# A change to a kernel

A Trainium2 kernel in Tile. Each change is traced through the code before it is run; then its result is given, and at the end why.

## The inputs

From the reference program:

~~~python
D_MODEL = 1024
BATCH = 1
SEQ = 1024
DEPTH = 2
HEAD_DIM = 64
DSW_GROUPS = ((128, 1), (512, 4), (2048, 16))
DSW_HEADS_PER_GROUP = 4
DSW_HEADS = DSW_HEADS_PER_GROUP * len(DSW_GROUPS)
SB_HEADS = D_MODEL // (4 * HEAD_DIM)
W_A = DSW_HEADS * HEAD_DIM
W_B = SB_HEADS * HEAD_DIM
OUT_A = DSW_HEADS_PER_GROUP * HEAD_DIM
OUT_B = W_B
N_IN = 3 * W_A + 3 * W_B + 2 * D_MODEL
BLOCK = 128
D_FF = 2816
CONV_WIDTH = 3
RMS_EPS = 1e-6
kernel_name = "hybrid_dilated_stickbreaking_gated_block"
_drawn_inputs = setup_inputs
def setup_inputs(seed: int = 0) -> dict:
    key = jax.random.key(seed)
    ks = jax.random.split(key, 12)
    f32 = jnp.float32
    x = jax.random.normal(ks[0], (BATCH, SEQ, D_MODEL), f32)
    norm1 = 1.0 + 0.05 * jax.random.normal(ks[1], (DEPTH, D_MODEL), f32)
    w_in = jax.random.normal(ks[2], (DEPTH, D_MODEL, N_IN), f32) * D_MODEL ** -0.5
    b_gate = 0.01 * jax.random.normal(ks[3], (DEPTH, 2 * D_MODEL), f32)
    w_br = jax.random.normal(ks[4], (DEPTH, OUT_A + OUT_B, D_MODEL), f32) * OUT_A ** -0.5
    w_o = jax.random.normal(ks[5], (DEPTH, D_MODEL, D_MODEL), f32) * D_MODEL ** -0.5
    norm2 = 1.0 + 0.05 * jax.random.normal(ks[6], (DEPTH, D_MODEL), f32)
    w_up = jax.random.normal(ks[7], (DEPTH, D_MODEL, 2 * D_FF), f32) * D_MODEL ** -0.5
    conv_w = jax.random.normal(ks[8], (DEPTH, CONV_WIDTH, D_FF), f32) * CONV_WIDTH ** -0.5
    conv_b = 0.01 * jax.random.normal(ks[9], (DEPTH, D_FF), f32)
    w_down = jax.random.normal(ks[10], (DEPTH, D_FF, D_MODEL), f32) * D_FF ** -0.5
    norm_f = 1.0 + 0.05 * jax.random.normal(ks[11], (D_MODEL,), f32)
    return {"x": x, "norm1": norm1, "w_in": w_in, "b_gate": b_gate, "w_br": w_br, "w_o": w_o,
            "norm2": norm2, "w_up": w_up, "conv_w": conv_w, "conv_b": conv_b, "w_down": w_down,
            "norm_f": norm_f}
def setup_inputs(seed=0):
    import zlib
    import numpy as np
    out = dict(_drawn_inputs(seed))
    spreads = {}
    factors = {'b_gate': 25.687, 'conv_b': 7.577}
    for name, (base, spread) in spreads.items():
        noise = np.random.default_rng([zlib.crc32(name.encode()), seed]).standard_normal(out[name].shape)
        drawn = base * np.exp(spread * noise) if base else spread * noise
        out[name] = __import__('jax').numpy.asarray(drawn.astype(out[name].dtype))
    for name, factor in factors.items():
        out[name] = (out[name] * factor).astype(out[name].dtype)
    return out
~~~

## The kernel

This version passes the check below. Parts that the changes do not touch are left out, as marked.

~~~python
import concourse.bass as bass
import concourse.tile as tile
from concourse import mybir
from concourse._compat import with_exitstack
from concourse.masks import make_identity
F32 = mybir.dt.float32
F32R = mybir.dt.float32r
I32 = mybir.dt.int32
BF16 = mybir.dt.bfloat16
AF = mybir.ActivationFunctionType
ALU = mybir.AluOpType
PSUM = bass.MemoryType.PSUM
DRAM = bass.MemoryType.DRAM
P = 128
T = 1024
D = 1024
KD = D // P
HF = 512
# ... lines 19 to 32 left out
GROUPS = (2, 2, 3, 4)
# ... lines 34 to 46 left out
def trunk_kernel(ctx, tc, x, norm1, w_in, b_gate, w_br, w_o, norm2, w_up, conv_w, conv_b, w_down, norm_f, out, depth=None, probe=None):
# ... lines 48 to 52 left out
    sb = ctx.enter_context(tc.tile_pool(name="sb", bufs=1))
# ... lines 54 to 86 left out
    xs = [dr.tile([P, KD, HF], F32, name=f"xs{n}") for n in range(2)]
    gs = dr.tile([KD, 2, P, 2, HF], F32, name="gs")
    gd = dr.tile([NF // 2, 7, P, 2, HF], F32, name="gd")
# ... lines 90 to 94 left out
    def kept_product(key):
        if key not in first_half_product:
            first_half_product[key] = dr.tile([P, HF], F32, name="q1")
# ... lines 98 to 101 left out
        return sb.tile([P, 512], dtype, tag="pt", bufs=PT, name=name)
    def big(name, dtype=F32):
        return sb.tile([P, 2, T], dtype, tag="e8", bufs=6, name=name)
    def quarter(name, dtype=F32, c=HF):
        return sb.tile([P, 2048 // c, c], dtype, tag="xa", bufs=4, name=name)
    def split(hi, lo, src):
        act.copy(hi, src)
        dve.tensor_tensor(lo, src, f32(hi), ALU.subtract)
    def weights(src, cols, place=None):
# ... lines 111 to 113 left out
        for r in range(0, KD, per):
            raw = sb.tile([P, per, cols], F32, tag="wr", bufs=NRAW, name="w_raw")
# ... lines 116 to 121 left out
            split(hi, lo, raw)
            got += [(hi[:, i, :], lo[:, i, :]) for i in range(per)]
        return got
    def product(o, pairs, first=True, last=True, share=False):
        n = len(pairs)
        quantum = 2 * 512 // o.shape[-1]
        for i, ((lh, ll), (rh, rl)) in enumerate(pairs):
            pe.matmul(o, lh, rh, start=(first and i == 0), stop=False, skip_group_check=share)
# ... lines 130 to 133 left out
    def drive(side, main, ratio, lead=0):
        due = 0.0
        for _ in range(lead):
            next(main, 0)
        for _ in side:
            due += ratio
            while due >= 1.0:
                due -= 1.0
                if next(main, 0) == 0:
# ... lines 143 to 145 left out
    def abreast(*gens):
        gens = list(gens)
        while gens:
            for g in list(gens):
                if next(g, 0) == 0:
# ... lines 151 to 153 left out
    def relay(*units, primed=False):
        if not primed:
            next(units[0])
        for i, u in enumerate(units):
            if i + 1 < len(units):
                next(units[i + 1])
            yield from u
    class Dense:
# ... lines 162 to 177 left out
        def ready(self, unit, most=1):
            while most and unit[3] < (READY if unit[2] else 1):
                next(unit[1])
                unit[3] += 1
                most -= 1
        def at(self, ahead, f):
            self.later.setdefault(self.count + ahead, []).append(f)
# ... lines 185 to 187 left out
        def fetch(self):
            def there(i):
                return i < 16 and {"N11", f"1{i // 8}", f"2{i // 8}", "v1", "v2"} <= self.done
            while self.kq < self.scored + 2 and there(self.kq):
                fetch_kq(self.kq)
                self.at(LEAD, lambda i=self.kq: self.done.add(f"F{i}"))
# ... lines 194 to 203 left out
        def step(self):
            while True:
# ... lines 206 to 220 left out
                word = next(self.now[1], 0)
# ... lines 222 to 226 left out
                elif word == "turn" or not self.now[2]:
# ... lines 228 to 255 left out
    def attend(dense, items):
        late = None
        for i, (name, first, rest, rate, make) in enumerate(items):
            if i == 0:
                dense.until(first)
# ... lines 261 to 269 left out
            for m, (t, p) in enumerate(micro):
                seq.append(t)
                if m == 0 and late:
                    seq.append(late)
                if m >= 1:
                    seq.append(micro[m - 1][1])
# ... lines 276 to 286 left out
            if pending or i + 1 == len(items):
                seq.append(late)
                late = None
            gap = max(1.0, len(seq) * 0.7 / max(1, len(nxt)))
            at = 0.0
            for j, f in enumerate(seq):
                if nxt and j >= at:
                    nxt.pop(0)()
                    at += gap
# ... lines 296 to 314 left out
    def new_h(n):
        H[n] = [
            sb.tile([P, KD, HF], F32R, tag=f"hh{n}", name=f"hh{n}"),
            sb.tile([P, KD, HF], F32R, tag=f"hl{n}", name=f"hl{n}"),
        ]
    X = [None, None]
    def new_x(n):
        X[n] = [quarter(f"x{n}") for _ in range(2)]
    def xc(n, e, sub=slice(0, HF)):
# ... lines 324 to 328 left out
    def x_in(n, h):
        if h == 0:
            X[n] = [None, None]
        X[n][h] = quarter(f"x{n}")
        nc.sync.dma_start(X[n][h], xs[n][:, 4 * h : 4 * h + 4, :])
    ACC = [None, None]
    def norm_add(n, e, first=False, sub=slice(0, HF), adds=None):
        if first:
            ACC[n] = sb.tile([P, HF], F32, tag="ql", bufs=2, name="nrm")
        acc = ACC[n]
        acc = acc[:, sub]
        sq = acc if first else small("sq")[:, sub]
        act.activation(sq, xc(n, e, sub), AF.Square)
        if not first:
            (adds or (dve if e % 3 == 1 else pool)).tensor_tensor(acc, acc, sq, ALU.add)
    def gain_in(n, e, sub=slice(0, HF)):
        x = xc(n, e, sub)
        act.mul(x, x, g1[:, 0, e : e + 1])
    def table(func, after):
        junk = sb.tile([P, 1], F32, tag="junk", name="junk")
        act.activation(junk, after, func, bias=eps[:, 0:1], scale=0.0)
    S, B = {}, {}
    def kept_f32(n, e):
        i = e % 4
        if n == 0 or e < 2:
            if e % 2 == 0:
                B[n, e] = sb.tile([P, 2, HF], F32, **(dict(tag="ot") if n else dict(tag="p4", bufs=4)), name="b_f32")
                B[n, e], B[n, e + 1] = B[n, e][:, 0, :], B[n, e][:, 1, :]
        elif e < 7:
            B[n, e] = small("b_f32")
        else:
            B[n, e] = sb.tile([P, HF], F32, tag="bias", name="b_f32")
        return B[n, e]
    def new_s(t):
        hi, lo = big("t_hi", F32R), big("t_lo", F32R)
        S[t] = [tuple(x.rearrange("p a (b c) -> p (a b) c", c=HF)[:, i, :] for x in (hi, lo)) for i in range(4)]
    def first_sum():
        new_s(3)
        for i in range(4):
            s3 = small("s3")
            dve.tensor_tensor(s3, B[0, 4 + i], B[0, i], ALU.subtract)
            split(*S[3][i], s3)
            yield
    def norm(n, gain, tag, then=None, keep=False):
# ... lines 373 to 389 left out
        for e in range(KD):
            hf = kept_f32(n, e) if keep else small("hf")
# ... lines 392 to 394 left out
            (pool if e % 2 and not (keep and n) else dve).tensor_tensor(lo, hf, f32(hi), ALU.subtract)
            if e < KD - 1:
                yield
    R = {}
# ... lines 399 to 405 left out
    def values_part(vt, w, ms):
        for m in ms:
            o = bank("ps", "v_ps")
            for j in range(2):
# ... lines 410 to 413 left out
                for k in range(KD):
                    hh, hl = h_part(n, k)
                    pairs.append(((hh[:, tok], hl[:, tok]), w[k]))
# ... lines 417 to 422 left out
            dve.tensor_tensor(vv[:, :, :, 64:128], ov, f32(vv[:, :, :, 0:64]), ALU.subtract)
            yield
    def keys_half(kt, w, n):
        o = bank("ps", "k_ps")
        yield from product(o, [(w[k], h_part(n, k)) for k in range(KD)])
        ka, kb = (kt[:, i, n * HF : (n + 1) * HF] for i in range(2))
        act.copy(ka[0:64], o[0:64])
        act.copy(kb[64:128], o[64:128])
        dve.tensor_tensor(ka[64:128], o[0:64], f32(ka[0:64]), ALU.subtract)
        dve.tensor_tensor(kb[0:64], o[64:128], f32(kb[64:128]), ALU.subtract)
        yield
    def queries_half(q, w, n, scale):
        qt, ql = q
        o = bank("ps", "q_ps")
        yield from product(o, [(w[k], h_part(n, k)) for k in range(KD)])
        qa, qb, la, lb = (a[:, i, n * HF : (n + 1) * HF] for a in (qt, ql) for i in range(2))
# ... lines 439 to 441 left out
        dve.scalar_tensor_tensor(la[0:64], o[0:64], scale, f32(qa[0:64]), ALU.mult, ALU.subtract)
        dve.scalar_tensor_tensor(lb[64:128], o[64:128], scale, f32(qb[64:128]), ALU.mult, ALU.subtract)
# ... lines 444 to 480 left out
    def parts(src, n, name):
        hi, lo = small(name + "h", F32R), small(name + "l", F32R)
        with tc.high_priority(offset=AHEAD):
            split(hi[:, :n], lo[:, :n], src[:, :n])
# ... lines 485 to 491 left out
    def stick_item(pr, s, qp):
# ... lines 493 to 518 left out
        def turn(kb):
            tp = bank("t", "sb_t")
            todo = blocks(kb)
            for c, (j, a) in enumerate(todo):
                pe.transpose(tp[:, c * P : c * P + P], rows[a][:, (kb + j) * P : (kb + j + 1) * P], ident)
            shared[kb] = parts(tp, len(todo) * P, "sb")
# ... lines 525 to 546 left out
    def near_item(pr, s):
# ... lines 548 to 550 left out
            R["on"] = sb.tile([P, 2, T], F32, tag="xa", bufs=4, name="on")
        q, k, vt, on, st = R["q0", pr], R["k0", pr], R["v0"], R["on"], R["st0", pr]
        slot = 2 * pr + s
        got, shared = {}, {}
        def score(m):
            if m == 0:
                shared["bias"] = sb.tile([P, 512], F32, tag="bias", name="bias0")
                dve.tensor_scalar(shared["bias"][:, 0:256], base0, SLOPES[slot], None, ALU.mult)
# ... lines 559 to 561 left out
            todo = []
            for j in range(2):
# ... lines 564 to 567 left out
                todo.append((b, c, zz))
            for b, c, zz in todo:
                pp = got[b // 4][:, 256 * (b % 4) + c : 256 * (b % 4) + 256]
                nm = st[:, 0, s, b : b + 1]
                dve.tensor_tensor_reduce(pp, zz, shared["bias"][:, c:256], 1.0, 3e38, ALU.add, ALU.min, nm)
# ... lines 573 to 582 left out
        def apply(i, some, n, first, last):
            if first:
# ... lines 585 to 587 left out
            for kb, bs in some:
                c0, nb = (bs[0] - 4 * n) * P, len(bs) * P
                for p in (0, 1):
                    pe.matmul(
# ... lines 592 to 594 left out
                        start=(first and w == 0 and p == 0),
# ... lines 596 to 599 left out
            if last:
                fold(on[64 * s : 64 * s + 64, pr, n * HF : (n + 1) * HF], o)
# ... lines 602 to 613 left out
        ):
            for i, some in enumerate(sets):
                micro.append(
# ... lines 617 to 634 left out
    def far_item(dense, pr, s, r, share):
        i = 8 * pr + 4 * s + r
        slot = 2 * pr + s
        if s == 0 and r == 0:
            R["st1", pr] = sb.tile([P, 2, 2, 2, 4], F32, tag="st1", bufs=2, name="st1")
            R["ot", pr] = None
# ... lines 641 to 644 left out
                bias = share["bias"] = sb.tile([P, 2, 256], F32, tag="bias", name="bias1")
# ... lines 646 to 674 left out
            pe.transpose(tp[:, 2 * P : 3 * P], pt[:, 384 + 256 * g : 512 + 256 * g], ident)
            shared[g] = parts(tp, 384, "p1")
        def apply(g):
            if r % 2 == 0 and g == 0:
                share["o"] = bank("o", "o1")
            o, oc, vt = share["o"], 256 * (r % 2), R["v", i][:, g]
            for p in (0, 1):
                pe.matmul(o[:, oc : oc + 256], vt[:, 0:P], shared[g][p][:, 0:256], start=(r % 2 == 0 and g == 0 and p == 0), stop=False, skip_group_check=True)
            for p in (0, 1):
                pe.matmul(o[:, oc + P : oc + 256], vt[:, P:256], shared[g][p][:, 256:384], start=False, stop=(r % 2 == 1 and g == 1 and p == 1), skip_group_check=True)
            if g == 1:
                dense.applied = i + 1
            if r % 2 == 1 and g == 1:
                if R["ot", pr] is None:
                    R["ot", pr] = sb.tile([P, T], F32, tag="ot", name="ot")
                fold(R["ot", pr][64 * s : 64 * s + 64, 512 * (r // 2) : 512 * (r // 2) + 512], o)
                if s == 1 and r == 3:
                    join(pr)
        return [score], [(lambda g=g: turn(g), lambda g=g: apply(g)) for g in range(2)]
    def near_stats(pr):
        sn = R["sn", pr] = sb.tile([P, 2, 2, 2, 4], F32, tag="sn", bufs=1, name="sn")
        nc.sync.dma_start(sn.rearrange("j a s n r -> j (a s) n r"), tok_view(dn[pr]))
    def factors(pr):
        sn, st = R["sn", pr], R["st1", pr]
        nat, far_ = (t.rearrange("j a s n r -> j a (s n r)") for t in (sn, st))
        w = sb.tile([P, 6, 16], F32, tag="sw", bufs=1, name="sw")
        f = R["f", pr] = sb.tile([P, 2, 2, 2, 4], F32, tag="sf", bufs=1, name="sf")
        ff = f.rearrange("j a s n r -> j a (s n r)")
        dve.tensor_tensor(w[:, 0, :], nat[:, 0, :], far_[:, 0, :], ALU.min)
        dve.tensor_tensor(w[:, 1, :], w[:, 0, :], nat[:, 0, :], ALU.subtract)
        dve.tensor_tensor(w[:, 2, :], w[:, 0, :], far_[:, 0, :], ALU.subtract)
        act.activation(w[:, 1:3, :], w[:, 1:3, :], AF.Exp)
        dve.tensor_tensor(w[:, 3, :], w[:, 1, :], nat[:, 1, :], ALU.mult)
        dve.tensor_tensor(w[:, 4, :], w[:, 2, :], far_[:, 1, :], ALU.mult)
        dve.tensor_tensor(w[:, 3, :], w[:, 3, :], w[:, 4, :], ALU.add)
        dve.reciprocal(w[:, 5, :], w[:, 3, :])
        dve.tensor_tensor(ff[:, 0, :], w[:, 1, :], w[:, 5, :], ALU.mult)
        dve.tensor_tensor(ff[:, 1, :], w[:, 2, :], w[:, 5, :], ALU.mult)
        R["fx", pr] = []
        for a in range(2):
            fx = sb.tile([P, 2, 4, 2, 64], F32, tag="p4", bufs=4, name="fx")
            for s in range(2):
                pool.tensor_copy(fx[:, :, :, s, :], f[:, a, s, :, :].unsqueeze(3).to_broadcast([P, 2, 4, 64]))
            R["fx", pr].append(fx.rearrange("p n r s c -> p n r (s c)"))
    def join(pr):
        fx, on, ot = R["fx", pr], R["on"], R["ot", pr]
        spread = []
        for n in range(2):
            for a in range(2):
                o = bank("to"[n], "j_ps")
                for r in range(4):
                    pe.matmul(o[:, r * P : (r + 1) * P], fx[a][:, n, r, :], ident, start=True, stop=True, skip_group_check=True)
                spread.append(o.rearrange("p (r j) -> p r j", r=4))
        mine = on[:, pr, :].rearrange("p (n j r) -> p n r j", n=2, r=4)
        other = ot.rearrange("p (r n j) -> p n r j", r=4, n=2)
        for n in range(2):
            t = small("jn").rearrange("p (r j) -> p r j", r=4)
            dve.tensor_tensor(t, other[:, n], spread[2 * n + 1], ALU.mult)
            dve.tensor_tensor(mine[:, n], mine[:, n], spread[2 * n], ALU.mult)
            dve.tensor_tensor(mine[:, n], mine[:, n], t, ALU.add)
    def half(n, k):
        return [(H[n][0][:, 4 * k + i, :], H[n][1][:, 4 * k + i, :]) for i in range(4)]
    def piece(src):
        hi = sb.tile([P, 512], F32R, tag="wh", bufs=4, name="w_hi")
        lo = sb.tile([P, 512], F32R, tag="wl", bufs=4, name="w_lo")
        split(hi, lo, src)
        return hi, lo
    def seven(o, w, b, first, last):
        for i, (rh, rl) in enumerate(b):
            c = slice(i * P, (i + 1) * P)
            pe.matmul(o, w[0][:, c], rh, start=(first and i == 0), stop=False, skip_group_check=True)
            pe.matmul(o, w[0][:, c], rl, start=False, stop=False, skip_group_check=True)
            pe.matmul(o, w[1][:, c], rh, start=False, stop=(last and i == 3), skip_group_check=True)
            if i == 1:
# ... lines 749 to 784 stand in the diff
    def zeros():
        none = sb.tile([P, 4, 256], F32, tag="ot", name="none")
        pool.memset(none, 0.0)
        for pr in range(2):
            for g in range(2):
                nc.sync.dma_start(tk[pr][:, :, 6 * g, :].rearrange("r p c -> p r c"), none)
    def pair(dense, l, offs, tiled, put):
        key = offs[0]
        def view(x, n=None):
            return x.rearrange("p (r j) -> p r j", r=4) if tiled else x
        def grid(o):
            return o.rearrange("p (j r) -> p r j", r=4) if tiled else o
        def ahead():
            w = weights(w_in[l][:, offs[0] : offs[0] + P], P)
            yield
            t, f = small("q1s"), small("rf")
            o = bank("ps", "r_ps")
            yield from product(o, [(w[k], h_part(1, k)) for k in range(4)])
            act.copy(view(t), grid(o))
            nc.sync.dma_start(kept_product(key), t)
            yield
            o = bank("ps", "r_ps")
            yield from product(o, [(w[k], h_part(1, k)) for k in range(4, KD)])
            dve.tensor_tensor(view(f), view(t), grid(o), ALU.add)
            put(0, 1, f, False)
            yield
        return (ahead, *pair_rest(dense, l, offs, put, view, grid, kept_product(key)))
    def pair_rest(dense, l, offs, put, view, grid, kept):
        raw = []
        def load():
            raw.append(sb.tile([P, 4, 512], F32, tag="ql", bufs=2, name="in_a"))
            for c in range(2):
                nc.sync.dma_start(
                    raw[0][:, 2 * c : 2 * c + 2, :].rearrange("p a (k n) -> p (a k) n", n=P),
                    w_in[l][:, offs[c] : offs[c] + P].rearrange("(k p) n -> p k n", p=P),
                )
        def run():
            if not raw:
                assert dense.loads.pop(0) is load
# ... lines 824 to 851 stand in the diff
            dve.tensor_tensor(view(u5), view(u1), grid(pc), ALU.add)
            w4 = piece(a22)
            if dense.loads:
                dense.loads.pop(0)()
            dense.last(0)
            yield "turn"
            yield
            yield from seven(pa, w7, S[3], False, True)
            dve.tensor_tensor(view(u5), view(u5), grid(pa), ALU.add)
            put(1, 0, u5, False)
            yield "turn"
            yield
            yield from seven(pc, w3, half(0, 1), False, True)
            dve.tensor_tensor(view(r2), view(r2), grid(pc), ALU.add)
            put(0, 0, r2, False)
            dense.last(1)
            yield "turn"
            yield
            for word in seven(pa, w4, S[4], False, True):
                yield "turn"
                yield
            dve.tensor_tensor(view(u1), view(u1), grid(pa), ALU.add)
            put(1, 1, u1, False)
            yield
        return run, load
    def pair_kq(dense, l, g, pr):
        off = 256 * g + P * pr
        def put(c, n, x, psum):
            hi = small("kq_h", F32R)
            lo = small("kq_l", F32R) if psum else x.bitcast(F32R)
            hv, lv, xv = (t if t is x and psum else t.rearrange("p (r j) -> p r j", r=4) for t in (hi, lo, x))
            if c:
                act.mul(hv, xv, -SCALE)
                dve.scalar_tensor_tensor(lv, xv, -SCALE, f32(hv), ALU.mult, ALU.subtract)
            else:
                act.copy(hv, xv)
                dve.tensor_tensor(lv, xv, f32(hv), ALU.subtract)
            for src, kind in ((hv, 2), (lv, 1)) if c else ((hv, 3), (lv, 4)):
                there = tk[pr][:, :, 6 * (g - 1) + kind, n * P : (n + 1) * P]
                nc.sync.dma_start(there.rearrange("r p j -> p r j"), f32(src))
            if (c, n) == (1, 1):
                dense.done.add(f"{g}{pr}")
        return pair(dense, l, (OFF_KA + off, OFF_QA + off), True, put)
    def pair_v(dense, l, g):
        def turn(c, n, f):
            tp = bank("s", "v_t")
            for r in range(4):
                pe.transpose(tp[:, r * P : (r + 1) * P], f[:, r * P : (r + 1) * P], ident)
            for r in (0, 2):
                tw = tp[:, r * P : (r + 2) * P].rearrange("p (r h c) -> p r h c", r=2, h=2)
                vv = small("vv", F32R).rearrange("p (r h c) -> p r h c", r=2, h=2)
                act.copy(vv[:, :, :, 0:64], tw)
                dve.tensor_tensor(vv[:, :, :, 64:128], tw, f32(vv[:, :, :, 0:64]), ALU.subtract)
                for h in range(2):
                    there = tv[c][h, r : r + 2, :, g - 1, n * P : (n + 1) * P]
                    nc.sync.dma_start(there.rearrange("r p c -> p r c"), f32(vv[:, :, h, :]))
            if (c, n) == (1, 1):
                dense.done.add(f"v{g}")
        def put(c, n, x, psum):
            f = x
            if psum:
                f = small("vf")
                act.copy(f.rearrange("p (r j) -> p r j", r=4), x)
            dense.at(4, lambda: turn(c, n, f))
        off = OFF_VA + 256 * g
        return pair(dense, l, (off, off + P), True, put)
    def pair_gate(dense, l, e):
        def put(c, n, x, psum):
            t = x
            if psum:
                t = small("gt")
                act.copy(t, x)
            nc.sync.dma_start(gs[e, n, :, c, :], t)
        return pair(dense, l, (OFF_G + e * P, OFF_G + D + e * P), False, put)
# ... lines 926 to 929 left out
        yield from product(o, [(w[k], h_part(n, k)) for k in range(KD)])
# ... lines 931 to 933 left out
    def residual_in():
        for n in range(2):
            for c in range(4):
                xr = sb.tile([P, T], F32, tag="ql", bufs=2, name="xr")
                t0 = n * HF + c * P
# ... lines 939 to 945 left out
    def mixer(l, pending):
        R.clear()
# ... lines 948 to 950 left out
        next(vectors)
# ... lines 952 to 962 left out
        dense.loads = [load for _, _, load in order]
        dense.side = [({"B02"}, zeros)] * (l == 0) + block_sums()
        def kq(name, pr, after, off, scale):
            offk, offq = (OFF_KB, OFF_QB) if name == "b" else (OFF_KA, OFF_QA)
            return [
                (None, after, keys(("k" + name, pr), l, offk + off), False),
                (name + str(pr), after, queries(("q" + name, pr), l, offq + off, scale), False),
            ]
        dense.main = [
            *kq("b", 1, set(), P, SCALE),
            ("v0", set(), values("v0", l, OFF_VA), False),
            *kq("0", 0, {"B07s"}, 0, -SCALE),
            *kq("0", 1, {"B17s"}, P, -SCALE),
            (None, {"N11s"}, vs[1][1](), True),
            *((None, {"N11s"}, kqs[g, 0][1](), True) for g in (1, 2)),
            (None, {"N11s"}, vs[2][1](), True),
            *((None, {"N11s"}, kqs[g, 1][1](), True) for g in (1, 2)),
        ]
        items = []
        for pr in range(2):
            for i in range(8):
                needs = ["b1"] if pr else []
                items.append((f"B{pr}{i}", needs, [], RATE[0], lambda pr=pr, i=i: stick_item(pr, i // 4, i % 4)))
        for pr in range(2):
            for s in range(2):
                items.append((f"N{pr}{s}", [f"0{pr}"], ["v0"], RATE[1], lambda pr=pr, s=s: near_item(pr, s)))
        for pr in range(2):
            share = {}
            for i in range(8):
                if i % 4 == 0:
                    share = {}
                items.append((f"T{pr}{i}", [f"F{8 * pr + i}"], [], RATE[2 + pr], lambda pr=pr, i=i, share=share: far_item(dense, pr, i // 4, i % 4, share)))
        attend(dense, items)
        oh = {}
        def branches():
            ob = sb.tile([P, 2, T], F32, tag="xa", bufs=4, name="ob_in")
            nc.sync.dma_start(ob, obd)
            R["ob"] = ob
        def in_two(nm):
            for src in (R["ob" if nm == "b" else "on"],):
                hi, lo = big("oh_" + nm, F32R), big("ol_" + nm, F32R)
                for n in range(2):
                    for c in range(2):
                        sl = slice(n * HF, (n + 1) * HF)
                        split(hi[:, c, sl], lo[:, c, sl], src[:, c, sl])
                oh[nm] = (hi, lo)
        branches()
        todo = [(n, e0 + i) for e0 in range(0, KD, 2) for n in range(2) for i in range(2)]
        gts, wbs, late = {}, [], []
        def gate_in(i):
            if i < len(todo):
                n, e = todo[i]
                gt = gts[i] = sb.tile([P, 2, HF], F32, tag="p4", bufs=4, name="gin")
                nc.sync.dma_start(gt, gs[e, n])
                for ab in range(2):
                    act.activation(gt[:, ab, :], gt[:, ab, :], AF.Sigmoid, bias=bg[:, 0, ab * KD + e : ab * KD + e + 1])
        def branch_in(i):
            if i < len(todo):
                e, wb = todo[i][1], big("br_w", F32R)
                raw = sb.tile([P, 4, 256], F32, tag="wr", bufs=NRAW, name="br_raw")
                nc.sync.dma_start(raw, w_br[l].rearrange("(k p) n -> p k n", p=P)[:, :, e * P : (e + 2) * P])
                parts_ = [[wb[:, h, 512 * q : 512 * q + 512].rearrange("p (k n) -> p k n", k=2) for h in range(2)] for q in range(2)]
                for q in (1, 0):
                    split(*parts_[q], raw[:, 2 * q : 2 * q + 2, :])
                wbs.append(parts_)
        def merged(n, e, m):
            act.copy(H[n][0][:, e, :], m)
            pool.tensor_tensor(H[n][1][:, e, :], m, f32(H[n][0][:, e, :]), ALU.subtract)
        residual = residual_in() if l == 0 else iter(())
        wo = [wo_chunk(l, n, e) for n in range(2) for e in range(KD)]
        for i in range(3):
            gate_in(i)
        dense.hooks = [lambda: in_two("b"), lambda: branch_in(0)]
        dense.finish()
# ... lines 1037 to 1043 stand in the diff
        seen = {}
        for i, ab in order:
            n, e = todo[i]
            sl = slice(n * HF, (n + 1) * HF)
            if i not in seen:
                if e == 0:
                    new_h(n)
                if i % 4 == 0:
                    wb = wbs.pop(0)
                if l and i in X_AT:
                    x_in(X_AT.index(i) // 2, X_AT.index(i) % 2)
            gt = gts[i]
            ec = slice((e % 2) * P, (e % 2 + 1) * P)
            if "ab"[ab] not in oh:
                in_two("a")
            o = bank("st"[ab], "br_ps")
            (wh, wl), (xh, xl) = wb[ab], oh["ab"[ab]]
            for _ in product(o, [((wh[:, c, ec], wl[:, c, ec]), (xh[:, c, sl], xl[:, c, sl])) for c in range(2)]):
                pass
            with tc.high_priority(offset=AHEAD):
                dve.tensor_tensor(gt[:, ab, :], gt[:, ab, :], o, ALU.mult)
            seen[i] = seen.get(i, 0) + 1
            if seen[i] == 1:
                continue
# ... lines 1068 to 1073 stand in the diff
            if i % 4 == 1:
                branch_in(i + 3)
            next(residual, None)
        merged(*late.pop(0))
        for _ in residual:
            pass
        table(AF.Sqrt, gt[:, 1, 0:1])
        S.clear()
        def first_half():
            yield from norm(0, g2[:, 0, :], "t", keep=True)
            yield from first_sum()
        drive(first_half(), relay(*wo, primed=True), 2.5, 36)
        return norm(1, g2[:, 0, :], "t", AF.Gelu, True)
    def ffn(l, pending, final):
        C, due, now = {}, {}, [0, 0]
        def at(ahead, f):
            due.setdefault(now[0] + ahead, []).append(f)
        def new_c(j):
            if j == 1:
                C[j] = [small("cv"), small("cv")]
                return None
            c = sb.tile([P, 2, HF], F32, **(dict(tag="ql", bufs=2) if j == 0 else dict(tag="p4", bufs=4) if j % 2 else dict(tag="ot")), name="cv")
            C[j] = [c[:, 0, :], c[:, 1, :]]
            return c.rearrange("p a b -> p (a b)")
        def taps(j):
            return [cw[:, i, j : j + 1] for i in range(3)], cb[:, 0, j : j + 1]
        def conv(j, u):
            tap, bias = taps(j)
            c = new_c(j)
            act.activation(c, u, AF.Identity, bias=bias, scale=tap[2])
            yield
            dve.scalar_tensor_tensor(c[:, 1:], u[:, 0 : T - 1], tap[1], c[:, 1:], ALU.mult, ALU.add)
            dve.scalar_tensor_tensor(c[:, 2:], u[:, 0 : T - 2], tap[0], c[:, 2:], ALU.mult, ALU.add)
            yield
            act.activation(c, c, AF.Gelu)
            yield
        def conv_half(j, n, o, halo):
            tap, bias = taps(j)
            if n == 0:
                new_c(j)
            c = C[j][n]
            act.activation(c, o, AF.Identity, bias=bias, scale=tap[2])
            dve.scalar_tensor_tensor(c[:, 1:], o[:, 0 : HF - 1], tap[1], c[:, 1:], ALU.mult, ALU.add)
            dve.scalar_tensor_tensor(c[:, 2:], o[:, 0 : HF - 2], tap[0], c[:, 2:], ALU.mult, ALU.add)
            if n == 0:
                dve.tensor_copy(halo, o[:, HF - 2 : HF])
            else:
                dve.scalar_tensor_tensor(c[:, 0:1], halo[:, 1:2], tap[1], c[:, 0:1], ALU.mult, ALU.add)
                dve.scalar_tensor_tensor(c[:, 0:2], halo, tap[0], c[:, 0:2], ALU.mult, ALU.add)
            act.activation(c, c, AF.Gelu)
        def gated(j, n, v):
            c = C[j][n]
            dve.tensor_tensor(c, c, v, ALU.mult)
            later = (2, 3, 4, 5, 7) if j == 1 else (3, 5, 7, 9, 11) if j == NF - 1 else (1, 4, 7, 11, 14)
            def less(dst, a, b):
                return lambda: pool.tensor_tensor(dst, a, b, ALU.subtract)
            if j % 2 == 0:
                c11, c12 = C[j]
                if n == 0:
                    at(3, lambda: spill(j, 0, c11))
                else:
                    at(4, less(c11, c12, c11))
                    at(6, lambda: spill(j, 5, c11))
            elif n == 1:
                s1, c12 = C[j - 1]
                c21 = C[j][0]
                at(1, less(c12, c, c12))
                at(1, less(s1, c, s1))
                at(later[0], lambda: spill(j, 6, c))
                at(later[1], lambda: spill(j, 2, c12))
                at(later[1], less(c, c21, s1))
                at(later[2], lambda: spill(j, 1, s1))
                at(later[3], lambda: spill(j, 4, c21))
                at(later[4], lambda: spill(j, 3, c))
        def spill(j, i, src):
            g = sb.tile([P, 2, HF], F32R, tag="p4", bufs=4, name="g")
            split(g[:, 0, :], g[:, 1, :], src)
            nc.sync.dma_start(gd[j // 2, i], f32(g))
        def chain(units):
            for _ in range(READY):
                next(units[0])
            for i, u in enumerate(units):
                now[1] = i
                then = units[i + 1] if i + 1 < len(units) else iter(())
                next(then, None)
                for word in u:
                    if word == "turn":
                        next(then, None)
# ... lines 1162 to 1167 left out
        def before(steps, n):
            while now[1] < n and next(steps, 0) != 0:
# ... lines 1170 to 1181 left out
        def up_plain(j, order, turns, extra):
# ... lines 1183 to 1188 left out
            for i, parts_ in enumerate(order):
                also = extra.get(i, iter(()))
                for _ in abreast(*(part(j, vv, n, w[vv], halo) for vv, n in parts_)):
                    next(also, None)
# ... lines 1193 to 1197 left out
        def sums():
            new_s(1)
            new_s(2)
            for i in range(4):
                b11, b12, b21, b22 = B[1, i], B[0, i], B[1, 4 + i], B[0, 4 + i]
                dve.tensor_tensor(b11, b12, b11, ALU.subtract)
                split(*S[1][i], b11)
                yield
                dve.tensor_tensor(b12, b22, b11, ALU.subtract)
                split(*S[2][i], b12)
                yield
                dve.tensor_tensor(b22, b21, b12, ALU.subtract)
                yield
        def last_sum():
            S[4] = half(0, 0)
            for i in range(4):
                split(*S[4][i], B[0, 4 + i])
                yield
        def up(j):
# ... lines 1217 to 1221 left out
            a11, a12, a21, a22 = (raw[:, i, :] for i in range(4))
            yield
            u = sb.tile([P, T], F32, tag="wr", bufs=NRAW, name="u")
            u1, u2 = u[:, HF:T], u[:, 0:HF]
            pool.tensor_tensor(u2, a11, a21, ALU.subtract)
            pool.tensor_tensor(a21, a21, a22, ALU.add)
            yield
            w1 = piece(a11)
            yield
            dve.tensor_tensor(a11, a21, a11, ALU.subtract)
            w5 = piece(a21)
            yield
            w6 = piece(a11)
            yield
            pool.tensor_tensor(a11, a12, a11, ALU.subtract)
            yield
            w3 = piece(a11)
# ... lines 1239 to 1242 left out
            w7 = piece(u2)
            yield
            yield from seven(pc, w5, S[1], True, True)
            act.copy(u5, pc)
            w2 = piece(a12)
            yield
            yield from seven(pa, w6, S[2], False, True)
            act.copy(u2, pa)
            w4 = piece(a22)
            yield "turn"
            yield
            yield from seven(pc, w3, half(0, 1), False, True)
            dve.tensor_tensor(u2, u2, pc, ALU.add)
            yield "turn"
            yield
            yield from seven(pa, w7, S[3], False, True)
# ... lines 1259 to 1267 left out
            if j < NF - 1:
                for word in seven(pa, w4, S[4], False, True):
                    next(cv)
                    yield "turn"
                    yield
                next(cv)
                at(3, lambda: next(cv))
                at(4, lambda: (gated(j, 0, u5), gated(j, 1, pa)))
            else:
                for word in seven(pa, w4, S[4], False, True):
                    yield "turn"
                    yield
                for i in (4, 6, 8):
                    at(i, lambda: next(cv))
                at(10, lambda: (gated(j, 0, u5), gated(j, 1, pa)))
            yield
        def down(box):
# ... lines 1285 to 1287 left out
            at = [sum(GROUPS[:g]) for g in range(len(GROUPS))]
            raws, ws, gp, temps, banks = {}, {}, {}, {}, {}
            state = {"g": 0, "w": 0}
            def load_raw(g, i, tag):
                q = at[g] + i
# ... lines 1293 to 1295 left out
            def load_g():
# ... lines 1297 to 1301 left out
                else:
                    t = sb.tile([P, GROUPS[g], 2, HF], F32R, tag=("hh0", "hl0", "hh1", "hl1")[s % 4], name="gd_in")
                gp[s] = []
                for i in range(GROUPS[g]):
                    nc.sync.dma_start(f32(t[:, i]), gd[at[g] + i, k])
                    gp[s].append((t[:, i, 0, :], t[:, i, 1, :]))
            def place(s, g):
                used = [tag for v in range(s, state["w"] + 1) for tag, _ in ws.get(v, ())]
# ... lines 1310 to 1312 left out
            def prep(s, most=3):
                while state["w"] < min(s + most, count):
# ... lines 1315 to 1322 left out
                    for i in range(m):
                        a11, a12, a21, a22 = raws[g, i]
                        if k == 0:
                            temps[i] = small("wd_s")
                            pool.tensor_tensor(temps[i], a11, a21, ALU.subtract)
                            src = a11
                        elif k == 1:
                            pool.tensor_tensor(a21, a21, a22, ALU.add)
                            dve.tensor_tensor(a11, a21, a11, ALU.subtract)
                            src = a11
                        elif k == 6:
                            dve.tensor_tensor(a11, a12, a11, ALU.subtract)
                            src = a11
                        else:
                            src = {2: temps[i], 3: a22, 4: a12, 5: a21}[k]
                        tag = place(s, g)
                        if tag == "p4":
                            w = sb.tile([P, 2, HF], F32R, tag="p4", bufs=4, name="wd")
                            w = (w[:, 0, :], w[:, 1, :])
                            split(*w, src)
                        else:
                            w = piece(src)
                        ws[v].append((tag, w))
                    state["w"] += 1
            def product_of(s, e, sub=slice(0, HF)):
# ... lines 1348 to 1363 left out
            def get(tags):
                return [bank(tags[e // 2], "d_ps") for e in range(4)]
# ... lines 1366 to 1375 left out
            for s, (g, k) in enumerate(flat):
# ... lines 1377 to 1381 left out
                elif s == 7:
                    for i in range(3):
                        load_raw(2, i, "e8")
                elif s == 14:
# ... lines 1386 to 1392 left out
                if k == 0:
                    banks[0] = banks[1] = banks[2] = banks[3] = get(main)
                elif k == 4:
                    banks[4] = get(other)
                elif k == 5:
                    banks[5] = banks[6] = get(main)
                if s == count - 2:
                    prep(s)
                    table(AF.Sqrt, xc(0, 0)[:, 0:1])
                    box.append(final(lambda k, e, sub=slice(0, HF): product_of(count - 7 + k, e, sub)))
# ... lines 1403 to 1418 left out
        units.append(down(box))
        steps = chain(units)
        drive(pending, before(steps, 2), 0.7, 2)
        with tc.manual_schedule(engines=IN_ORDER):
            for _ in before(steps, NF):
                pass
        for _ in steps:
# ... lines 1426 to 1428 left out
    def enter(l):
        def go(rest):
            x_move(0, True)
            heads[l] = [head(l)]
            next(heads[l][0])
# ... lines 1434 to 1442 left out
    def leave(rest):
        ss = sb.tile([P, 8], F32, tag="ss", bufs=2, name="ss")
        fs = sb.tile([P, 8], F32, tag="ss", bufs=2, name="fs")
        ys = [sb.tile([P, 4, D], F32, tag=tag, name="y") for tag in ("hh0", "hl0")]
        def factor(n, cs, tag="t"):
# ... lines 1448 to 1452 left out
            dve.reciprocal(fs[:, a:b], ss[:, a:b])
# ... lines 1454 to 1458 left out
        def out_part(n, c, d2, tp):
            y, d = ys[n][:, c, d2 * HF : (d2 + 1) * HF], slice(d2 * HF, (d2 + 1) * HF)
            f = fs[:, 4 * n + c : 4 * n + c + 1]
# ... lines 1462 to 1465 left out
            t0 = n * HF + c * P
# ... lines 1467 to 1491 left out
        next(last)
        some = [turned(1, 0, d2) for d2 in range(2)]
        next(last)
# ... lines 1495 to 1497 left out
        next(last)
        next(last)
        for d2 in range(2):
            out_part(*turned(1, 1, d2))
        some = [turned(1, c, 1, "t") for c in (2, 3)]
# ... lines 1503 to 1506 left out
    def first():
        gb = sb.tile([P, T], F32, tag="ot", name="gb")
        warm = sb.tile([P, 8], F32, tag="ss", bufs=2, name="warm")
        act.activation(warm[:, 0:1], eps, AF.Sqrt)
        wp = bank("t", "warm")
        for _ in range(WARM):
            pe.matmul(wp[:, 0:P], ident, ident, start=True, stop=True)
        for n in range(2):
            new_h(n)
            for c in range(4):
                t0 = n * HF + c * P
                xr = sb.tile([P, T], F32, tag="p4", bufs=4, name="xr")
                nc.sync.dma_start(xr, xin[t0 : t0 + P, :])
                if n == 0 and c == 0:
                    nc.sync.dma_start(gb, norm1[0].partition_broadcast(P))
                sq = sb.tile([P, T], F32, tag="ql", bufs=2, name="xsq")
                ss = sb.tile([P, 8], F32, tag="ss", bufs=2, name="ss")
                act.activation(sq, xr, AF.Square, accum_out=ss[:, 0:1])
                act.activation(ss[:, 1:2], ss[:, 0:1], AF.Sqrt, bias=eps[:, 0:1], scale=1.0 / D)
                dve.reciprocal(ss[:, 2:3], ss[:, 1:2])
                for e0 in (0, 4):
                    hd = slice(e0 * P, (e0 + 4) * P)
                    dve.scalar_tensor_tensor(xr[:, hd], xr[:, hd], ss[:, 2:3], gb[:, hd], ALU.mult, ALU.mult)
                    tp = bank("s", "x_t")
                    for e in range(4):
                        pe.transpose(tp[:, e * P : (e + 1) * P], xr[:, (e0 + e) * P : (e0 + e + 1) * P], ident)
                    tv = tp.rearrange("p (e t) -> p e t", e=4)
                    hi, lo = (h[:, e0 : e0 + 4, c * P : (c + 1) * P] for h in H[n])
                    split(hi, lo, tv)
                yield
    def setup(l):
        todo = [(g2, norm2[l : l + 1]), (bg, b_gate[l : l + 1]), (cw, conv_w[l]), (cb, conv_b[l : l + 1])]
        todo.append((g1, norm1[l + 1 : l + 2] if l + 1 < depth else norm_f.rearrange("(a d) -> a d", a=1)))
        raw = (sb.tile([P, 2, HF], F32, tag="ot", name="raw_c") if l else big("raw_c")).rearrange("p a (b c) -> p (a b) c", c=P)
        rows = []
        for i, (dst, src) in enumerate(todo):
            rows.append(src.shape[0] * (src.shape[1] // P))
# ... lines 1544 to 1546 left out
        at = [sum(rows[:i]) for i in range(len(rows) + 1)]
        for i, n in enumerate(rows):
            pe.transpose(pt[:, at[i] : at[i + 1]], raw[:n, i, :], ident[:n, :n])
        for i, (dst, src) in enumerate(todo):
            dve.tensor_copy(dst.rearrange("p a c -> p (a c)"), pt[:, at[i] : at[i + 1]])
        yield
    with tc.manual_schedule(engines={mybir.EngineType.PE}):
        pending = first()
        next(pending)
# ... lines 1556 to 1559 left out
def kernel(**inputs):
# ... lines 1561 to 1565 left out
    for name in _INS:
        a = np.ascontiguousarray(inputs[name])
        arrays[f"in_{name}_dram"] = a
        args.append(nc.dram_tensor(f"in_{name}_dram", a.shape, mybir.dt.from_np(a.dtype), kind="ExternalInput").ap())
    args.append(nc.dram_tensor("out_0_dram", (1, T, D), F32, kind="ExternalOutput").ap())
# ... lines 1571 to 1574 left out
~~~

## The check

Each version is built for the chip and then run in the instruction-level simulator with its race detector on. The run must end, and the outputs must be finite and agree with the reference within bounds. A version can fail by a data race, a semaphore race, a deadlock, NaN or inf, wrong values, a read of memory that it has not written, or a refusal by the build. The simulator fills memory that was never written with NaN and refuses most reads of bytes that still belong to an earlier tile. Tile gives a tile its slot at its first write; tiles of one tag take their slots in the order in which the code first writes them, while other ready work may be reordered; a deadlock over slots is found when the kernel is built.

## Change 1, to the kernel above

~~~diff
--- before.py
+++ after.py
@@ -749,36 +749,48 @@
                 yield
     def block_sums():
         keep = {}
+        S.clear()
+        def at(t, i):
+            if t == 3 and i < 2:
+                if "o" not in keep:
+                    keep["o"] = sb.tile([P, 2, HF], F32, tag="ot", name="h_sum2")
+                return keep["o"][:, i, :]
+            if "r" not in keep:
+                keep["r"] = quarter("h_sum")
+            return keep["r"][:, i, :]
         def first(t, a, b, i):
-            if i == 0:
-                if "r" not in keep:
-                    keep["r"] = quarter("h_sum")
-                new_s(t)
-            r, (ah, al), (bh, bl) = keep["r"][:, i, :], a()[i], b()[i]
+            r, (ah, al), (bh, bl) = at(t, i), a()[i], b()[i]
             pool.tensor_tensor(r, f32(al), f32(bl), ALU.subtract)
             pool.tensor_tensor(r, r, f32(ah), ALU.add)
             pool.tensor_tensor(r, r, f32(bh), ALU.subtract)
         def further(t, a, i):
             if t == 4:
                 S[4] = half(0, 0)
-            elif i == 0:
-                new_s(t)
             r, (ah, al) = keep["r"][:, i, :], a()[i]
             dve.tensor_tensor(r, f32(ah), r, ALU.subtract)
             dve.tensor_tensor(r, r, f32(al), ALU.add)
         def in_two(t, i):
-            split(*S[t][i], keep["r"][:, i, :])
+            if t not in S:
+                new_s(t)
+            split(*S[t][i], at(t, i))
         b11, b12, b21, b22 = (lambda n=n, k=k: half(n, k) for k in range(2) for n in (1, 0))
         todo = []
+        def plan(after, steps):
+            for k in range(max(steps) + 1):
+                todo.append((after, lambda fs=steps.get(k, ()): [g() for g in fs]))
         def series(after, t, f, lag, gap):
-            at = {}
+            steps = {}
             for i in range(4):
-                at.setdefault(i * gap, []).append(lambda i=i: f(i))
-                at.setdefault(i * gap + lag, []).append(lambda i=i: in_two(t, i))
-            for k in range(3 * gap + lag + 1):
-                todo.append((after, lambda fs=at.get(k, ()): [g() for g in fs]))
-        series({"B17"}, 3, lambda i: first(3, b22, b12, i), 6, 5)
-        series({"N01s"}, 1, lambda i: first(1, b12, b11, i), 6, 5)
+                steps.setdefault(i * gap, []).append(lambda i=i: f(i))
+                steps.setdefault(i * gap + lag, []).append(lambda i=i: in_two(t, i))
+            plan(after, steps)
+        def third(i):
+            return lambda: first(3, b22, b12, i)
+        def cast(i):
+            return lambda: in_two(3, i)
+        plan({"B14"}, {0: [third(0)], 6: [third(1)]})
+        plan({"B17"}, {0: [third(2)], 1: [cast(0)], 4: [cast(1)], 6: [third(3)], 9: [cast(2)], 14: [cast(3)]})
+        series({"N01s"}, 1, lambda i: first(1, b12, b11, i), 7, 6)
         series({"N11s"}, 2, lambda i: further(2, b22, i), 1, 1)
         series({"plain", "01", "v0"}, 4, lambda i: further(4, b21, i), 1, 1)
         return todo
@@ -824,28 +836,28 @@
                 load()
             a11, a12, a21, a22 = (raw[0][:, i, :] for i in range(4))
             yield
+            pool.tensor_tensor(a21, a21, a22, ALU.add)
+            yield
+            yield
+            dve.tensor_tensor(a11, a21, a11, ALU.subtract)
+            w6 = piece(a11)
+            yield
+            pool.tensor_tensor(a12, a12, a11, ALU.subtract)
+            pool.tensor_tensor(a11, a22, a11, ALU.subtract)
+            w5 = piece(a21)
+            yield
             u = sb.tile([P, T], F32, tag="wr", bufs=NRAW, name="u")
             u1, u2 = u[:, HF:T], u[:, 0:HF]
             nc.sync.dma_start(u1, kept)
-            pool.tensor_tensor(u2, a11, a21, ALU.subtract)
-            yield
-            pool.tensor_tensor(a21, a21, a22, ALU.add)
-            yield
-            yield
-            dve.tensor_tensor(a11, a21, a11, ALU.subtract)
-            w6 = piece(a11)
-            yield
-            pool.tensor_tensor(a11, a12, a11, ALU.subtract)
-            w5 = piece(a21)
-            yield
-            w7 = piece(u2)
+            yield
+            w7 = piece(a11)
             yield
             u5 = small("u5")
             pa, pc = bank("ps", "i_a"), bank("ps", "i_c")
             yield from seven(pa, w6, S[2], True, True)
             r2 = u2
             dve.tensor_tensor(view(r2), view(u1), grid(pa), ALU.add)
-            w3 = piece(a11)
+            w3 = piece(a12)
             yield "turn"
             yield
             yield from seven(pc, w5, S[1], True, True)
@@ -1037,7 +1049,6 @@
         if l == 0:
             for n in range(2):
                 new_x(n)
-        next(wo[0])
         next(residual, None)
         order = [(i, ab) for ab in (1, 0) for i in range(AHEAD_B)]
         order += [(i, ab) for i in range(AHEAD_B, len(todo)) for ab in range(2)]
@@ -1068,6 +1079,8 @@
             m = small("mrg")
             dve.tensor_tensor(m, gt[:, 0, :], gt[:, 1, :], ALU.add)
             late.append((n, e, m))
+            if i == 11:
+                next(wo[0])
             if len(late) > 1:
                 merged(*late.pop(0))
             gate_in(i + 3)
~~~

### Trace

**Step 1. Hunks in order.**
- Hunk 1a, `block_sums`: adds `S.clear()` and `at(t, i)`. The first two chunks of sum 3 go to a new `[P, 2, HF]` tile of tag "ot". Every other chunk stays in `keep["r"]` (tag "xa").
- Hunk 1b: `new_s(t)` (two tiles of tag "e8") moves from `first`/`further` into `in_two`.
- Hunk 1c: a `plan` helper. Sum 3 is split between "B14" and "B17". Sum 1 goes from lag 6, gap 5 to lag 7, gap 6.
- Hunk 2, `pair_rest.run`: the in-place weight algebra is rewritten, now also writing `a12`. `u` (tag "wr") and the `kept` load come later.
- Hunk 3, the merge part of `mixer`: `next(wo[0])` moves from before the loop to the i == 11 trip.

**Step 2. Algebra of hunk 2.** Call the loaded values A11, A12, A21, A22.
- Old: u2 = A11−A21; a21 = A21+A22; a11 = A21+A22−A11 (w6); a11 = A12−A21−A22+A11 (w3); w5 = a21; w7 = u2.
- New: a21 = A21+A22; a11 = A21+A22−A11, then `w6 = piece(a11)`. `a12, a12, a11, SUBTRACT` gives A12−A21−A22+A11, and `w3 = piece(a12)` takes it. `a11, a22, a11` gives A22−(A21+A22−A11) = A11−A21, and `w7 = piece(a11)` takes it.

All four match, apart from fp32 rounding of the order of one addition.

**Step 3. Does anything still need the original A12 or A11?** `up` has `w2 = piece(a12)`, so the same use is looked for here. After the hunk, `run` reads only `w4 = piece(a22)`, and a22 is never written. The products A11·B11 and A12·B21 are made in `ahead` from fresh `weights(...)` over k 0..3 and k 4..7, not from `raw`. The overwritten a12 therefore has the single reader w3.

**Step 4. Order of the in-place operations.** w6's split reads a11 on ScalarE and VectorE. Pool then reads a11 for a12, and Pool next overwrites a11. Program order as traced is read, read, write, and Tile makes the semaphores for the cross-engine write-after-read. Both Pool instructions take the same partitions on SBUF operands, so each Q7 core meets its own 16 partitions. All operands are fp32 in SBUF, which Pool may touch.

**Step 5. Is u1 or u2 used before it exists?** The first read is `view(u1)` in the r2 addition, after seven(w6), and `nc.sync.dma_start(u1, kept)` is traced three yields earlier. `r2 = u2` is first written by that addition, as `view(u1) + grid(pa)`, and u2 is no longer read before it. The DRAM tile `kept` is written in `ahead` as before.

**Step 6. Yields and slots of `run`.** Old yields before u5: 1 after load, 2 after u, 3, 4, 5 after w6, 6 after w5, 7 after w7. New: 1, 2 after the addition, 3, 4 after w6, 5 after w5, 6 after u, 7 after w7. Both count seven, so "turn" alignment holds.

w6 and w5 come one step earlier, and tags "wh"/"wl" have 4 slots. A unit gives turns after w3's piece, after w4's piece, after seven(w7), after seven(w3) and inside seven(w4). If each turn moves the next unit one step, after the one it makes when chosen, its w6 is cast at the third turn, when w3 and w4 are live, and w5 at the fourth. That makes three of four slots. Even if cast earlier, they wait on matmuls of the present unit, which do not need them. The dispatcher's own lines are left out. `u` now takes its "wr" slot later, which only shortens its life.

**Step 7. `at` for every trip of sum 3.**
- third(0), third(1) at B14: t == 3 and i < 2, so `keep["o"][:, 0]` and `[:, 1]`.
- third(2), third(3) at B17 steps 0 and 6: `keep["r"][:, 2]` and `[:, 3]` of a `[P, 4, 512]` tile.
- Casts: step 1 reads o[0], step 4 o[1], step 9 r[2], step 14 r[3].

Each cast follows its write. `todo` is one list, with B14 ahead of B17. Item names `f"B{pr}{i}"` include B14, so that gate can open. Closures bind i through function arguments and fs by default, so there is no late binding.

**Step 8. Sums 1, 2 and 4.** For t = 1 the writer is `first` into r[i] at steps 0, 6, 12, 18, and the casts are at 7, 13, 19, 25. `max(steps)+1` is 26 steps, so the last cast is included. Slots r[2] and r[3] were cast for sum 3 earlier in the same list. `further(2, …)` reads r[0..3], all written by sum 1: b22−(b12−b11). Sum 4 reads those in turn. `keep["r"]` exists from third(2), so there is no missing key or unwritten read.

**Step 9. Is `new_s` skipped through a stale key?** In layer 1, S would still hold keys 1 to 4 of the ffn, and `if t not in S` would reuse dead tiles. `S.clear()` runs when `block_sums()` is called in each `mixer`, which closes it. Could something pending still need the old S? The readers are the `up` units, traced before `down`; the visible part of `down` uses `gp` and `ws`. For t = 4, `further` sets `S[4] = half(0, 0)` before `in_two`, so no new pair of tiles is taken. The mixer's later `S.clear()` precedes `first_sum`, unchanged.

**Step 10. Tag "ot", one slot.** Width is 2·512·4 = 4096 bytes, equal to `[P, T]`, so there is no growth. Earlier users include `gb` in `first`, `none` in `zeros` (listed before at "B02"), and in layer 1 `raw_c` and ffn tiles. The next user is `R["ot", pr]`, first written when T01 folds. The last read of h_sum2 is cast(1), five entries into the B17 group, with all four N items between. The second stage of `vectors` is left out; nothing printed puts it past B14.

**Step 11. Tag "e8", six slots.** The `new_s` call for S[3] comes one step later, for S[1] seven steps later, for S[2] one. The order 3, 1, 2 is kept. Tags of keys and queries are left out; S's only readers are `seven` calls, so S[1] coming later holds no slot longer. Do the seven's find S? The side list after N01s grows from 22 to 26 steps before sum 2's five, and the pairs wait on N11s. The stepping code is left out, so the margin is not countable. This stays the main exposure.

**Step 12. Hunk 3.** i = 11 reaches the added line exactly once, on its second `seen`. `relay(..., primed=True)` runs after the loop, so wo[0] is primed. The last `branch_in` with effect is at i = 9 (argument 12), so its "wr" raw precedes those of wo. The weights are now held for less time than before.

**Step 13. Weighing.** No printed line leads to a failure. The riskiest new access is h_sum2 in the single "ot" slot across B14 to B17. It is closed by the ordered list with `4: [cast(1)]` ahead of the T items' `R["ot", pr]`. Next is the longer sum 1 schedule against the first seven on S[2]. A pass is forecast, with a slot deadlock as the likeliest alternative.

Verdict before the run: it passes the check (chance of passing: 79 in 100).

### Result

The version passed the check. It also gave the right result on a Trainium2 chip.

## Why change 1 passed

A near version deadlocked:

~~~text
DeadlockException: Deadlock detected!
Tile wd_raw_10551 (needed by I-10552, InstDMACopy from kernel.py::1306) is waiting for a slot of tag 'e8' of pool 'sb' (bufs=6); all of that tag's slots are held by t_hi_7151, t_hi_7336, t_hi_7338, t_lo_7152, t_lo_7337, t_lo_7339.
Tile bias0_14640 (needed by I-14641, InstTensorScalarPtr from kernel.py::558) is waiting for a slot of tag 'bias' of pool 'sb' (bufs=1); all of that tag's slots are held by bias0_14444.
Tile gd_in_11022 (needed by I-11023, InstDMACopy from kernel.py::1318) is waiting for a slot of tag 'hl1' of pool 'sb' (bufs=1); all of that tag's slots are held by gd_in_10826.
[cut]
~~~

From that version to this one:

~~~diff
--- before.py
+++ after.py
@@ -750,4 +750,5 @@
     def block_sums():
         keep = {}
+        S.clear()
         def at(t, i):
             if t == 3 and i < 2:
~~~

The weakest place is `if t not in S:` in `in_two`. The old code called `new_s(t)` for sums 3, 1 and 2 whenever i was 0; now a fresh pair is taken only if the key is absent. When layer 1 begins, `S` still holds keys 3, 1 and 2 from layer 0's `first_sum` and `sums`. The new `S.clear()` in `block_sums()` empties it, so sums 3, 1 and 2 each take new "e8" tiles; sum 4 uses `half(0, 0)`.

The near version differs only by that line. Without it, layer 1's `split(*S[t][i], at(t, i))` writes layer 0's tiles, whose last access thus moves into the next layer. Three sums with `t_hi` and `t_lo` each make six tiles, and "e8" has `bufs=6`. The message lists exactly three `t_hi` and three `t_lo` as holders. `wd_raw_10551` waits for them, and `load_raw(2, i, "e8")` in `down` is a printed request of that kind. That load is needed before layer 1 can reach the late accesses that would free the slots: a cycle. That the listed holders are layer 0's pairs is likely, since the message does not name the layer. The deciding rule, which is Tile's and which the message fits: a tile keeps its slot until its last traced access. The pass on the chip is a run result.

The trace in hindsight. Step 9 decided it: it found the stale keys and the line that removes them. Its words "would reuse dead tiles" are false: the reuse makes them live, so all six "e8" slots stay held and the build deadlocks. Recounts agree: seven yields before and after, 22 steps becoming 26 for sum 1, five for sum 2, and `branch_in(12)` at i = 9 as the last with effect. Step 11 left the margin of the longer schedule open and relied on left-out stepping code; steps 6 and 10 also touched left-out lines. The pass settles those doubts for this version.

To carry over. When allocation moves behind a test such as `if t not in S`, check that the dictionary is emptied before each reuse across layers; a stale entry can prolong old tiles and exhaust their tag's slots.
